# A change to a kernel

A Trainium2 kernel in Tile. Each change is traced through the code before it is run; then its result is given, and at the end why.

## The inputs

From the reference program:

~~~python
D_MODEL = 1024
BATCH = 1
SEQ = 512
DEPTH = 1
GRID_W = 64
CTX_LEN = 256
N_Q_HEADS = 8
N_KV_HEADS = 2
HEAD_DIM = 64
GROUP = N_Q_HEADS // N_KV_HEADS
ATTN_DIM = N_Q_HEADS * HEAD_DIM
KV_DIM = N_KV_HEADS * HEAD_DIM
CONV_DIM = D_MODEL - ATTN_DIM
MIX_DIM = ATTN_DIM + CONV_DIM
CONV_K = 3
OFF_K = ATTN_DIM
OFF_V = OFF_K + KV_DIM
OFF_B = OFF_V + KV_DIM
OFF_C = OFF_B + CONV_DIM
OFF_U = OFF_C + CONV_DIM
MIX_IN_DIM = OFF_U + CONV_DIM
D_FF = 2816
N_MOD = 9
ROPE_THETA = 10000.0
Q_BLOCK = 128
ATTN_SCALE = HEAD_DIM ** -0.5
EPS = 1e-6
D_MIX = D_MODEL
RET_HEADS = 4
RET_WIDTH = D_MIX // 2
RET_DK = RET_WIDTH // RET_HEADS
RET_DV = RET_WIDTH // RET_HEADS
GLA_HEADS = 4
GLA_WIDTH = D_MIX - RET_WIDTH
GLA_DV = GLA_WIDTH // GLA_HEADS
GLA_DK = GLA_DV // 2
GLA_RANK = 16
GLA_GATE_NORM = 16.0
CHUNK = 64
ROPE_BASE = 10000.0
N_KEYS = 128
N_EXPERTS = N_KEYS * N_KEYS
PEER_HEADS = 8
PEER_TOPK = 16
PEER_DQ = 256
PEER_BLOCK = 128
N_MOD_2 = 6
IN_COLS = sum(IN_SIZES)
def setup_inputs(seed=0):
    out = dict(first_inputs(seed))
    for name, value in second_inputs(seed + 1).items():
        if name != "x":
            out[name + "_2"] = value
    return out
def setup_inputs(seed=0):
    import zlib
    import numpy as np
    out = dict(_drawn_inputs(seed))
    spreads = {}
    factors = {'norm_ffn1': 4.836,
     'q_norm': 8.0,
     'k_norm': 8.0,
     'attn_out_norm': 3.888,
     'conv_out_norm': 3.896,
     'norm_ffn2': 5.283,
     'norm1_w_2': 5.11,
     'norm2_w_2': 4.561,
     'gla_gk_bias_f_2': 7.121,
     'gla_gk_bias_b_2': 7.716,
     'norm_f_w_2': 2.837}
    for name, (base, spread) in spreads.items():
        noise = np.random.default_rng([zlib.crc32(name.encode()), seed]).standard_normal(out[name].shape)
        drawn = base * np.exp(spread * noise) if base else spread * noise
        out[name] = __import__('jax').numpy.asarray(drawn.astype(out[name].dtype))
    for name, factor in factors.items():
        out[name] = (out[name] * factor).astype(out[name].dtype)
    return out
~~~

## The kernel

This version passes the check below. Parts that the changes do not touch are left out, as marked.

~~~python
from contextlib import ExitStack
import numpy as np
import concourse.bass as bass
import concourse.tile as tile
from concourse import mybir
F32 = mybir.dt.float32
F16 = mybir.dt.float16
U32 = mybir.dt.uint32
I32 = mybir.dt.int32
AF = mybir.ActivationFunctionType
ALU = mybir.AluOpType
AX = mybir.AxisListType.X
MUL, ADD, SUB = ALU.mult, ALU.add, ALU.subtract
P = 128
D = 1024
KT = 8
T = 512
NT = 4
TC = 256
DFF = 2816
NJ = 22
EPS = 1e-6
NEG = -3.0e38
WS = 64.0
AS = 0.125
US = 4.0
GS = 16.0
GPAT = "DPDP"
# ... lines 29 to 48 left out
    def rope(nf):
        inv = (f(10000.0) ** (-np.arange(nf, dtype=f) / f(nf))).astype(f)
        ang = np.concatenate([row[:, None] * inv, col[:, None] * inv], 1).astype(f)
        return [a.reshape(NT, P, 2 * nf).transpose(1, 0, 2).reshape(P, -1).astype(f) for a in (np.cos(ang), np.sin(ang))]
# ... lines 53 to 62 left out
class Rot:
    def __init__(self, items):
        self.items, self.i = items, 0
    def __call__(self):
        r = self.items[self.i % len(self.items)]
        self.i += 1
        return r
def shp(ap, shape):
    if len(shape) == 1:
        return ap
    names = "abcde"[:len(shape)]
    return ap.rearrange(f"p ({' '.join(names)}) -> p {' '.join(names)}", **dict(zip(names, shape)))
class Buf:
    def __init__(self, ap, off, n):
        self.ap, self.off, self.n = ap, off, n
    def f(self, *shape, at=0):
        n = int(np.prod(shape))
        assert at + n <= self.n
        return shp(self.ap[:, at:at + n], shape)
    def h(self, *shape, at=0):
        n = int(np.prod(shape))
        assert at % 2 == 0 and n % 2 == 0 and at + n <= 2 * self.n
        return shp(self.ap[:, at // 2:(at + n) // 2].bitcast(F16), shape)
    def u(self, *shape, at=0):
        n = int(np.prod(shape))
        return shp(self.ap[:, at:at + n].bitcast(U32), shape)
NARENA = 51900
def build(tc, A, cst, coff, out, stop=None, dbg=None):
# ... lines 91 to 93 left out
    sb = es.enter_context(tc.tile_pool(name="sb", bufs=1))
    psp = es.enter_context(tc.tile_pool(name="psp", bufs=1, space=bass.MemoryType.PSUM))
    drp = es.enter_context(tc.tile_pool(name="drp", bufs=1, space=bass.MemoryType.DRAM))
    es.enter_context(tc.manual_schedule())
    es.enter_context(nc.allow_non_contiguous_dma(reason="strided weight tiles"))
    V, S, G, PE, SP = nc.vector, nc.scalar, nc.gpsimd, nc.tensor, nc.sync
    arena = sb.tile([P, NARENA], F32, name="arena")
    holes = [(0, NARENA)]
    def al(n, top=False):
        n = -(-n // 8) * 8
        for i in (range(len(holes) - 1, -1, -1) if top else range(len(holes))):
            o, m = holes[i]
            if m >= n:
                if top:
                    holes[i] = (o, m - n)
                    b = Buf(arena[:, o + m - n:o + m], o + m - n, n)
                else:
                    holes[i] = (o + n, m - n)
                    b = Buf(arena[:, o:o + n], o, n)
                if holes[i][1] == 0:
                    holes.pop(i)
                return b
        raise MemoryError(f"arena: {n} wanted, {holes}")
    def fr(*bs):
        for b in bs:
            holes.append((b.off, b.n))
        holes.sort()
        i = 0
        while i + 1 < len(holes):
            if holes[i][0] + holes[i][1] == holes[i + 1][0]:
                holes[i] = (holes[i][0], holes[i][1] + holes[i + 1][1])
                holes.pop(i + 1)
            else:
                i += 1
    def room(n):
        return any(m >= n for _, m in holes)
    banks = [psp.tile([P, 512], F32, name=f"bank{i}") for i in range(8)]
    def checkpoint(name, ap):
        if dbg is not None and name in dbg:
            n = ap.shape[1:]
            o = dbg[name][:ap.shape[0], :int(np.prod(n))]
            if len(n) > 1:
                o = shp(o, tuple(n))
            G.dma_start(o, ap)
        if stop == name:
            raise Stop
    def mm(o, l, r, start=True, stop=True):
        PE.matmul(o, l, r, start=start, stop=stop)
    def tr(o, i):
        PE.transpose(o, i, (ident if i.dtype == F32 else ident16)[:i.shape[0], :i.shape[0]])
    def mm3(o, ws, xs, first=True, last=True):
        n = len(ws)
        for k in range(n):
            (wh, wl), (xh, xl) = ws[k], xs[k]
            mm(o, wh, xh, first and k == 0, False)
            mm(o, wh, xl, False, False)
            mm(o, wl, xh, False, last and k == n - 1)
    def act(o, i, f=AF.Copy, **kw):
        S.activation(o, i, f, **kw)
    flip = [0]
    def copy(o, i):
        flip[0] ^= 1
        if flip[0]:
            act(o, i)
        else:
            V.tensor_copy(o, i)
    def stt(o, a, s, b, op0, op1):
        V.scalar_tensor_tensor(o, a, s, b, op0=op0, op1=op1)
    def tt(o, a, b, op, e=None):
        (e or V).tensor_tensor(o, a, b, op=op)
    def tsc(o, a, s, op, s2=None, op2=None, e=None):
        if op2 is None:
            (e or V).tensor_scalar(o, a, s, None, op0=op)
        else:
            (e or V).tensor_scalar(o, a, s, s2, op0=op, op1=op2)
    W4 = {k: v[0] for k, v in A.items() if len(v.shape) == 4}
    W = {k: (v[0] if len(v.shape) == 3 and v.shape[0] == 1 else v) for k, v in A.items()}
    def cdma(o, key, eng=None):
        a, n = coff[key]
        (eng or S).dma_start(o, cst[:, a:a + n])
    NSTG, NRAW, NSPL = 2, 2, 5
    stg_free = [al(2048) for _ in range(NSTG)]
    raw_free = [al(2048) for _ in range(NRAW)]
    spl_free = [al(2048) for _ in range(NSPL)]
    q_load, q_raw, q_split = [], [], []
    staged, ready = {}, {}
    def pump_load():
        while q_load and stg_free:
            key, fn = q_load.pop(0)
            staged[key] = stg_free.pop(0)
            fn(staged[key])
            q_split.append(key)
        while q_raw and raw_free:
            key, fn = q_raw.pop(0)
            staged[key] = raw_free.pop(0)
            fn(staged[key])
    info = {}
    def pump_split(n=99):
        pump_load()
        while q_split and spl_free and n > 0:
            key = q_split.pop(0)
            b, s = staged.pop(key), spl_free.pop(0)
            m, sc_ = info[key]
            hi, lo = s.h(m), s.h(m, at=s.n)
            for c in range(0, m, 1024):
                e = min(c + 1024, m)
                act(hi[:, c:e], b.f(m)[:, c:e], scale=sc_)
                stt(lo[:, c:e], b.f(m)[:, c:e], sc_, hi[:, c:e], MUL, SUB)
            ready[key] = s
            stg_free.append(b)
            pump_load()
            n -= 1
    def need(key):
        while key not in ready:
            before = len(ready)
            pump_split(1)
            assert len(ready) > before, (key, q_split[:3], len(spl_free), len(stg_free), list(staged))
        return ready[key]
    def need_raw(key):
        pump_load()
        return staged[key]
    def done_raw(key):
        raw_free.append(staged.pop(key))
        pump_load()
    def done(key):
        spl_free.append(ready.pop(key))
    def ring(lst, n, size=2048):
        while len(lst) > n:
            fr(lst.pop())
        while len(lst) < n:
            lst.append(al(size))
    def wload(key, w, r0, nk, c0, ncol, raw=False, scale=WS):
        src = w[r0:r0 + nk * P, c0:c0 + ncol].rearrange("(k p) c -> p k c", p=P)
        info[key] = (nk * ncol, scale)
        (q_raw if raw else q_load).append((key, lambda b: SP.dma_start(b.f(nk, ncol), src)))
    def wk(b, nk, ncol, c0, n=P):
        h, l = b.h(nk, ncol), b.h(nk, ncol, at=2048)
        return [(h[:, k, c0:c0 + n], l[:, k, c0:c0 + n]) for k in range(nk)]
    small = lambda n: al(n).f(n)
    ident, ones, iota = small(P), small(P), small(P)
    ident16 = al(64).h(P)
    vec, mods, mods2, sc, eps, mcol = small(256), small(144), small(96), small(32), small(8)[:, 0:1], small(64)
    rst = al(768).f(768)
    tmpb = [al(512) for _ in range(3)]
    tmps = [b.f(512) for b in tmpb]
    tmp = Rot(tmps)
    m3 = mods.rearrange("p (n j) -> p n j", j=2)
    m23 = mods2.rearrange("p (n j) -> p n j", j=2)
    mcv = mcol.rearrange("p (a k) -> p a k", k=8)
# ... lines 243 to 245 left out
    vi, r = {}, [0, 0]
    def vrow(t, name, ap, n):
        S.dma_start(rows[t][r[t]:r[t] + n, :], ap)
        vi[name] = 128 * t + r[t]
        r[t] += n
# ... lines 251 to 261 left out
    b_xt, b_ct = al(4096), al(2048)
    xtok, ctok = b_xt.f(NT, D), b_ct.f(2, D)
    SP.dma_start(xtok, A["x"][0].rearrange("(a p) d -> p a d", p=P))
    SP.dma_start(ctok, A["ctx"][0].rearrange("(a p) d -> p a d", p=P))
    vrow(1, "b_mod", r8b(A["b_mod_2"]), 48)
    vrow(1, "final_norm", r8(A["final_norm"]), 8)
    vrow(1, "norm1", r8b(A["norm1_w_2"]), 8)
# ... lines 269 to 280 left out
    cols = lambda name, n: vec[:, vi[name]:vi[name] + n]
    scv = sc.rearrange("p (k j) -> p k j", j=4)
    act(sc.rearrange("p (k j) -> p j k", j=4), vec[:, 0:32].rearrange("p (j k) -> p j k", j=4), AF.Silu)
    for n in range(8):
        wload(("ada", n), W["w_ada"], 0, KT, 256 * n, 256, raw=True)
    rest = [("ada", n) for n in range(8, 36)] + [("mod", n) for n in range(24)]
    moditems = list(rest)
    def put_mod():
        if rest:
            kind, n = rest.pop(0)
            wload((kind, n), W["w_ada"] if kind == "ada" else W["w_mod_2"], 0, KT, 256 * n, 256, raw=True)
    for ch in range(11):
        for g in range(2):
            wload(("f1", ch, g), W["w_ffn1_in"], 0, KT, DFF * g + 256 * ch, 256)
            put_mod()
    for n in range(8):
        for hh in range(2):
            wload(("f1o", n, hh), W["w_ffn1_out"], 11 * P * hh, 11, P * n, P)
            put_mod()
            put_mod()
    b_x, b_c = al(4096), al(2048)
    xT, cT = b_x.f(KT, T), b_c.f(KT, TC)
    pump_load()
    bk = Rot(banks)
    for k in range(KT):
        b = bk()
        for a in range(NT):
            tr(b[:, P * a:P * a + P], xtok[:, a, P * k:P * k + P])
        copy(xT[:, k, :], b)
    for k in range(0, KT, 2):
        b = bk()
        for kk in range(2):
            for a in range(2):
                tr(b[:, 256 * kk + P * a:256 * kk + P * a + P], ctok[:, a, P * (k + kk):P * (k + kk) + P])
        copy(cT[:, k:k + 2, :], b.rearrange("p (a b) -> p a b", a=2))
    fr(b_xt, b_ct)
    checkpoint("xT", b_x.f(4096))
    def mods_pe(key, dst, bias, pair, b, b2):
        w = need_raw(key).f(KT, 256)
        for k in range(KT):
            mm(b[0:2, 0:256], scv[:, k, 2 * pair:2 * pair + 2], w[:, k, :], k == 0, k == KT - 1)
        done_raw(key)
        t = tmp()
        act(t[0:2, 0:256], b[0:2, 0:256])
        n0 = key[1] * 2
        for q in range(2):
            tr(b2[:, 2 * q:2 * q + 2], t[0:2, P * q:P * q + P])
        V.tensor_tensor(dst[:, n0:n0 + 2, :], b2[:, 0:4].rearrange("p (n j) -> p n j", j=2),
                        vec[:, bias + n0:bias + n0 + 2].unsqueeze(2).to_broadcast([P, 2, 2]), op=ADD)
    for n in range(8):
        mods_pe(("ada", n), m3, vi["b_ada"], 0, banks[n % 4], banks[4 + n % 4])
    checkpoint("mods01", mods[:, 0:32])
    macc = Rot([rst[:, 0:256], rst[:, 256:512], rst[:, 512:768]])
    def mods_dve(key, bank):
        kind, n = key
        ada = kind == "ada"
        both = n < 20 if ada else n < 8
        pair = 0 if ada else 1
        w = need_raw(key).f(KT, 256)
        accs = []
        for j in range(2 if both else 1):
            acc = macc()
            cl = lambda k: scv[:, k, 2 * pair + j:2 * pair + j + 1]
            tsc(acc, w[:, 0, :], cl(0), MUL)
            for k in range(1, KT):
                stt(acc, w[:, k, :], cl(k), acc, MUL, ADD)
            accs.append(acc)
        done_raw(key)
        return (key, accs, bank)
    def mods_fin(item):
        (kind, n), accs, bank = item
        dst, bias = (m3, vi["b_ada"]) if kind == "ada" else (m23, vi["b_mod"])
        na = len(accs)
        for j, acc in enumerate(accs):
            for q in range(2):
                tr(bank[:, 256 * j + P * q:256 * j + P * q + P], acc[:, P * q:P * q + P])
        d = dst[:, 2 * n:2 * n + 2, 0:na]
        V.tensor_reduce(d.rearrange("p n j -> p j n"), bank[:, 0:256 * na].rearrange("p (j n c) -> p j n c", j=na, n=2),
                        axis=AX, op=ADD)
        tt(d, d, vec[:, bias + 2 * n:bias + 2 * n + 2].unsqueeze(2).to_broadcast([P, 2, na]), ADD)
    pend = []
    def mhook(i):
        if pend:
            mods_fin(pend.pop(0))
        if moditems and moditems[0] in staged:
            pend.append(mods_dve(moditems.pop(0), banks[6 + (i & 1)]))
    def sumsq(srcs, bank, N):
        acc = tmps[0][:, :N]
        act(acc, srcs[0], AF.Square)
        for i, s_ in enumerate(srcs[1:]):
            q = tmps[1 + i % 2][:, :N]
            act(q, s_, AF.Square)
            tt(acc, acc, q, ADD)
        mm(bank[:, :N], ones, acc)
    def rstd(bank, N, n, o):
        act(o, bank[:, :N], AF.Sqrt, bias=eps, scale=1.0 / n)
        V.reciprocal(o, o)
    def split(src, hi, lo, add=0.0):
        if isinstance(add, float):
            act(hi, src)
            tt(lo, src, hi, SUB)
        else:
            act(hi, src, AF.Identity, bias=add)
            stt(lo, src, add, hi, ADD, SUB)
    def norm_mod(src, N, bank, r_, g, m, i_sh, i_sc, j, dst, mc):
        sumsq([src[:, k, :] for k in range(KT)], bank, N)
        rstd(bank, N, D, r_)
        stt(mcv[:, mc, :], m[:, 8 * i_sc:8 * i_sc + 8, j], 1.0, cols(g, 8), ADD, MUL)
        for k in range(KT):
            t = tmp()[:, :N]
            stt(t, src[:, k, :], mcv[:, mc, k:k + 1], r_, MUL, MUL)
            split(t, dst[0][:, k, :], dst[1][:, k, :], m[:, 8 * i_sh + k, j:j + 1])
    def hpair(b, n):
        return b.h(KT, n), b.h(KT, n, at=KT * n)
    hk = lambda h, a=None, b=None: [(h[0][:, k, a:b], h[1][:, k, a:b]) for k in range(h[0].shape[1])]
    b_h, b_hc = al(4096), al(2048)
    hx, hc = hpair(b_h, T), hpair(b_hc, TC)
    norm_mod(xT, T, banks[6], rst[:, 0:512], "norm_ffn1", m3, 0, 1, 0, hx, 0)
    norm_mod(cT, TC, banks[7], rst[:, 512:768], "norm_ffn1", m3, 0, 1, 1, hc, 1)
    checkpoint("h1", hx[0])
    checkpoint("h1l", hx[1])
    def ffn(tag, ctx, hook):
        N = 768 if ctx else 512
        acts = [al(N) for _ in range(NJ)]
        sets = Rot([(banks[0], banks[1], banks[2]), (banks[3], banks[4], banks[5])])
        X, C = hk(hx), (hk(hc) if ctx else None)
        for j in range(NJ):
            ch, jj = divmod(j, 2)
            b0, b1, b2 = sets()
            for g, b in ((0, b0), (1, b1)):
                w = wk(need((tag, ch, g)), KT, 256, P * jj)
                mm3(b, w, X)
                if ctx:
                    mm3(b2[:, 256 * g:256 * g + 256], w, C)
                if jj == 1:
                    done((tag, ch, g))
            a = acts[j]
            ah, al_ = a.h(N), a.h(N, at=N)
            t1 = tmp()
            act(t1, b0, AF.Silu, scale=1.0 / WS)
            stt(t1, b1, AS / WS, t1, MUL, MUL)
            split(t1, ah[:, 0:512], al_[:, 0:512])
            if ctx:
                t2 = tmp()[:, 0:256]
                act(t2, b2[:, 0:256], AF.Silu, scale=1.0 / WS)
                stt(t2, b2[:, 256:512], AS / WS, t2, MUL, MUL)
                split(t2, ah[:, 512:768], al_[:, 512:768])
            hook(2 * j)
            pump_split(1)
            hook(2 * j + 1)
            pump_split(1)
        return acts
    def ffn_out(tag, acts, ctx, gx, gc, hook):
        N = 768 if ctx else 512
        sets = Rot([(banks[0], banks[1]), (banks[2], banks[3])])
        A_ = [(a.h(N), a.h(N, at=N)) for a in acts]
        for n in range(KT):
            b0, b1 = sets()
            for hh in range(2):
                w = wk(need((tag, n, hh)), 11, P, 0)
                aa = A_[11 * hh:11 * hh + 11]
                mm3(b0, w, [(h[:, 0:512], l[:, 0:512]) for h, l in aa], hh == 0, hh == 1)
                if ctx:
                    mm3(b1[:, 0:256], w, [(h[:, 512:768], l[:, 512:768]) for h, l in aa], hh == 0, hh == 1)
                done((tag, n, hh))
                hook(2 * n + hh)
                if hh == 0:
                    pump_split(1)
                hook(2 * n + hh)
            stt(xT[:, n, :], b0, gx[:, n:n + 1], xT[:, n, :], MUL, ADD)
            if ctx:
                stt(cT[:, n, :], b1[:, 0:256], gc[:, n:n + 1], cT[:, n, :], MUL, ADD)
            pump_split(1)
        fr(*acts)
    acts = ffn("f1", True, mhook)
    for ch in range(9):
        wload(("mix", ch), W["w_mix_in"], 0, KT, 256 * ch, 256)
    for n in range(4):
        wload(("mixo", n), W["w_mix_out"], 0, KT, 256 * n, 256)
    for ch in range(11):
# ... lines 461 to 463 left out
        for hh in range(2):
            wload(("f2o", n, hh), W["w_ffn2_out"], 11 * P * hh, 11, P * n, P)
    wload(("inc", "lr"), W["w_in_2"], 0, KT, 3584, 32)
    for ch in (2, 3, 4, 5, 9, 10, 11):
        wload(("inc", ch), W["w_in_2"], 0, KT, 256 * ch, 256)
    for ch in (0, 1, 2, 3, 4, 5, 6, 7, "lr", 8, 9, 10, 11, 12, 13):
# ... lines 470 to 477 left out
    HG = 0.5 / (WS * AS)
    tsc(mcv[:, 2:4, :], m3[:, 16:24, :].rearrange("p k j -> p j k"), HG, MUL)
    ffn_out("f1o", acts, True, mcv[:, 2, :], mcv[:, 3, :], mhook)
    while moditems or pend:
        mhook(0)
        mhook(1)
    checkpoint("modsx", m3[:, :, 0])
    checkpoint("mods2", m23[:, :, 0])
# ... lines 486 to 488 left out
    norm_mod(cT, TC, banks[7], rst[:, 512:768], "norm_mix", m3, 3, 4, 1, hc, 1)
    norm_mod(xT, T, banks[6], rst[:, 0:512], "norm_mix", m3, 3, 4, 0, hx, 0)
# ... lines 491 to 496 left out
    IW = 1.0 / WS
    hxk, hck = hk(hx), hk(hc)
    def tokmm(o, h, tt_, w):
        xs = [(a[:, P * tt_:P * tt_ + P], b[:, P * tt_:P * tt_ + P]) for a, b in h]
        mm3(o, xs, w)
    def put_v(st, src):
        vs = src.rearrange("p (g d) -> p g d", g=2)
        act(v2[:, st, :, 1, :], vs, scale=IW)
        stt(v2[:, st, :, 0, :], vs, IW, v2[:, st, :, 1, :], MUL, SUB)
        G.tensor_copy(v2[:, st, :, 2, :], v2[:, st, :, 0, :])
# ... lines 507 to 512 left out
        b, b2 = banks[2 + 2 * (a % 2)], banks[3 + 2 * (a % 2)]
# ... lines 514 to 519 left out
    for ch in range(3):
# ... lines 521 to 528 left out
    bk = Rot([banks[6], banks[7], banks[0], banks[1]])
    for ch in range(3, 9):
# ... lines 531 to 549 left out
    cdma(b_rp.f(128, at=128), "sin1")
# ... lines 551 to 555 left out
    G.tensor_tensor(sq, allqk, allqk, op=MUL)
    V.tensor_reduce(ss, sq, axis=AX, op=ADD)
    act(ss, ss, AF.Sqrt, bias=eps, scale=1.0 / 64)
# ... lines 559 to 581 left out
    for o, n, src in ((0, 2, kct), (2, NT, rof[:, :, 8:10, :])):
# ... lines 583 to 588 left out
    bk = Rot(banks)
# ... lines 590 to 611 left out
        s_ = spair()
# ... lines 613 to 615 left out
        for j, (c0, c1) in enumerate(((0, 512), (512, 768))):
# ... lines 617 to 620 left out
        for j, (c0, c1) in enumerate(((0, 512), (512, 768))):
            act(p[:, c0:c1], s_[j][:, 0:c1 - c0], AF.Exp, bias=n[:, 2:3], accum_out=sums[:, a, h, j:j + 1])
        return p
    def ptrans(h, a, p):
        if a == 0:
            pT[h] = b_pt[h % 2].h(6, 2, T)
        for c in range(2):
            b = ptr()
            for i in range(3):
                tr(b[:, P * i:P * i + P], p[:, P * (3 * c + i):P * (3 * c + i) + P])
            src = b[:, 0:384].rearrange("p (s t) -> p s t", s=3)
            hi = pT[h][:, 3 * c:3 * c + 3, 0, P * a:P * a + P]
            act(hi, src)
            tt(pT[h][:, 3 * c:3 * c + 3, 1, P * a:P * a + P], src, hi, SUB)
    def pv(h):
        g, e = h // 4, h % 2
        b = banks[7]
        for st in range(6):
            lh = v2[:, st, g, 1:3] if e == 0 else v2[:, st, g, 0:2]
            lh = lh.rearrange("p a d -> p (a d)")
            for i in range(2):
                mm(b, lh, pT[h][:, st, i, :], st == 0 and i == 0, st == 5 and i == 1)
        t = tmp()
        m0, x0 = 64 * e, 64 * (1 - e)
        act(t[m0:m0 + 64, :], b[x0:x0 + 64, :])
        tt(oT[m0:m0 + 64, h // 2, :], b[m0:m0 + 64, :], t[m0:m0 + 64, :], ADD)
    prev = None
# ... lines 648 to 653 left out
        prev = (*u, p)
# ... lines 655 to 671 left out
        t, t2 = tmp(), tmp()
# ... lines 673 to 678 left out
    for i, (src, g, bank) in enumerate(((gb, "conv_out", banks[6]), (oT, "attn_out", banks[7]))):
        sumsq([src[:, k, :] for k in range(4)], bank, T)
        rstd(bank, T, 512, rst[:, 0:512])
# ... lines 682 to 687 left out
    tsc(mcv[:, 2, :], m3[:, 40:48, 0], IW, MUL)
    def proj_add(tag, gate, src, hook=lambda n: None):
        bk = Rot(banks[0:4])
        for n in range(4):
            w = need((tag, n))
            for q in range(2):
                b = bk()
                mm3(b, wk(w, KT, 256, P * q), src)
                nn = 2 * n + q
                stt(xT[:, nn, :], b, gate[:, nn:nn + 1], xT[:, nn, :], MUL, ADD)
            done((tag, n))
            pump_split(1)
            hook(n)
# ... lines 701 to 703 left out
    acts = ffn("f2", False, lambda i: None)
    tsc(mcv[:, 2, :], m3[:, 64:72, 0], HG, MUL)
    ffn_out("f2o", acts, False, mcv[:, 2, :], None, lambda i: None)
    checkpoint("x3", b_x.f(4096))
    sumsq([xT[:, k, :] for k in range(KT)], banks[6], T)
    rstd(banks[6], T, D, rst[:, 0:512])
# ... lines 710 to 714 left out
    DK = b_lg.f(8, 8, at=32)
# ... lines 716 to 737 left out
    TM = b_T.f(6 * P)
# ... lines 739 to 743 left out
    GU = b_gu.f(512)
# ... lines 745 to 750 left out
    SR = lambda d, c: bSR[d, c].f(4, P)
    SG = lambda d, c: bSG[d, c].f(2, 256)
    for b in bSG.values():
        G.memset(b.f(512), 0.0)
    def log_decay(h, nt, la, w):
        b_l = al(P)
        L_ = b_l.f(P)
# ... lines 758 to 760 left out
        t1, t2 = tmps[0], tmps[1]
# ... lines 762 to 777 left out
    IN2 = {"rq": (0, 2), "rk": (2, 2), "rv": (4, 2), "rg": (6, 2), "gq": (8, 1), "gk": (9, 1), "gv": (10, 2), "gg": (12, 2)}
    def tokproj(tag, name, h, nt, evac):
        c, n = IN2[name]
        ws = [wk(need((tag, c + i)), KT, 256, 0, 256) for i in range(n)]
        bk = Rot(banks[0:4])
        for a in range(nt):
            b = bk()
            for i in range(n):
                tokmm(b[:, 256 * i:256 * i + 256], h, a, ws[i])
            evac(a, b[:, 0:256 * n])
        for i in range(n):
            done((tag, c + i))
    b_ct, b_c, b_hc = al(2048), al(2048), al(2048)
    ctok, cT, hc = b_ct.f(2, D), b_c.f(KT, TC), hpair(b_hc, TC)
    S.dma_start(ctok, A["ctx_2"][0].rearrange("(a p) d -> p a d", p=P))
    bk = Rot(banks)
    for k in range(0, KT, 2):
        b = bk()
        for kk in range(2):
# ... lines 797 to 802 left out
    RKS = 128.0 ** -0.5
# ... lines 804 to 814 left out
    for d in range(2):
# ... lines 816 to 822 left out
        copy(SR(d, 0 if d == 0 else 3), banks[d].rearrange("p (h v) -> p h v", h=4))
    def diag(d, c, src):
        for a in range(2):
            copy(SG(d, c)[64 * a:64 * a + 64, :, P * a:P * a + P], src[64 * a:64 * a + 64, :, P * a:P * a + P])
# ... lines 827 to 853 left out
    cdma(b_r2.f(256, at=256), "sin2")
    for b_ in (b_rq, b_rk):
        x_ = b_.f(NT, 4, 2, 64)
# ... lines 857 to 867 left out
        x_ = b_.f(NT, 512)
# ... lines 869 to 889 left out
    M = b_M.f(4, P)
    Q = b_Q.f(2, 4, P)
# ... lines 892 to 925 left out
        e, s_ = (t.rearrange("p (h v) -> p h v", h=4) for t in (ef, sf))
        ov = o.rearrange("p (h v) -> p h v", h=4)
        act(s_, ov, AF.Square)
        V.tensor_reduce(st, s_, axis=AX, op=ADD)
        act(st, st, AF.Sqrt, bias=eps, scale=1.0 / P)
# ... lines 931 to 1018 left out
    X = [b.f(2, 2, P) for b in b_X[:2]]
# ... lines 1020 to 1023 left out
        cs = slice(P * c, P * c + P)
# ... lines 1025 to 1060 left out
    b_h = al(4096)
    hx = hpair(b_h, T)
# ... lines 1063 to 1068 left out
        for hh in range(2):
# ... lines 1070 to 1079 left out
    NE, GE = P, 8
    NGR = NE // GE
    ring(spl_free, 2)
    ring(raw_free, 0)
# ... lines 1084 to 1089 left out
    def dn_load():
        e = se[0]
        if e < NE:
            SP.dma_start(b_dn[e % 2].f(D), W["peer_down_2"][P * e:P * e + P, :])
            se[0] += 1
# ... lines 1095 to 1109 left out
    def s_mm():
        e = se[2]
        se[2] += 1
        dt_ = b_DT[e % 2]
        dh, dl = dt_.h(KT, P), dt_.h(KT, P, at=1024)
        b = sbk()
        mm3(b[:, 0:ND], [(dh[:, k], dl[:, k]) for k in range(KT)], Xd)
        sg[e] = al(ND, top=True)
        act(sg[e].f(ND), b[:, 0:ND], AF.Gelu, scale=IW)
    def s_step():
        s_tr()
        s_mm()
    for _ in range(2):
        dn_load()
    NV = NT * 8 * 2 * 16
    b_V, b_I, b_TS, b_PO = al(NV), al(NV), al(NV // 2), al(NV // 2)
    Vt, It = b_V.f(NT, 8, 32), b_I.u(NT, 8, 32)
    TS, PO = b_TS.f(NT, 8, 16), b_PO.u(NT, 8, 16)
# ... lines 1128 to 1131 left out
    def top16(v, i, x):
        V.max(v[:, 0:8], x)
        V.max_index(i[:, 0:8], v[:, 0:8], x)
        V.match_replace(x, v[:, 0:8], x, NEG)
        V.max(v[:, 8:16], x)
        V.max_index(i[:, 8:16], v[:, 8:16], x)
    bgq, cands = [], []
    def bg(n):
        for _ in range(min(n, len(bgq))):
            bgq.pop(0)()
    def second(h, a, cd):
        top16(TS[:, a, h], PO[:, a, h], cd)
    def first(h, a, sv):
        for i in range(2):
            top16(Vt[:, a, h, 16 * i:16 * i + 16], It[:, a, h, 16 * i:16 * i + 16], sv[:, i])
        cd = cr()
        tt(cd.f(16, 16), Vt[:, a, h, 0:16].unsqueeze(2).to_broadcast([P, 16, 16]),
           Vt[:, a, h, 16:32].unsqueeze(1).to_broadcast([P, 16, 16]), ADD, G)
        cands.append((h, a, cd.f(256)))
        if len(cands) > 1:
            second(*cands.pop(0))
# ... lines 1153 to 1165 left out
        for aa in range(2):
# ... lines 1167 to 1230 left out
    gscr = drp.tile([NB, P, P, 32], F32, name="gscr")
# ... lines 1232 to 1235 left out
    def gates_out(b, nb, q):
        Gs = b_Gs[nb % 2].f(P, 32)
        act(Gs[:, :, 4 * q:4 * q + 4], b.rearrange("p (t i) -> p i t", t=4))
        if q == 7:
            SP.dma_start(gscr[nb], Gs)
    def gates(a, hook):
        hkT = b_hkT.f(2, 3, P)[:, a % 2]
        for q in range(32):
# ... lines 1244 to 1262 left out
    def ghook(q):
        if q % 8 == 3 and se[2] < 25:
            s_step()
        if q % 4 == 1:
            pump_split(1)
# ... lines 1268 to 1287 left out
        acc, ac = b_acc.f(D), b_ac.f(P)
        ix = b_ix.ap[:, 0:P].bitcast(I32)
        nr = len(b_row)
        def issue(n):
            if n < 2 * P:
                G.indirect_dma_start(out=b_row[n % nr].f(D), out_offset=None,
                                     in_=W["peer_down_2" if n < P else "peer_up_2"],
                                     in_offset=bass.IndirectOffsetOnAxis(ap=ix[:, n % P:n % P + 1], axis=0))
# ... lines 1296 to 1310 left out
    def step(g, n=1):
        for _ in range(n):
            if next(g, 1):
                return
    b_Gt = [al(4 * ND) for _ in range(2)]
    wt = {}
    def load_gates(gr, hf):
        if gr < NGR:
            SP.dma_start(b_Gt[hf].f(NB, 4, 32),
                         gscr[:, :, GE * gr + 4 * hf:GE * gr + 4 * hf + 4, :].rearrange("b p i t -> p b i t"))
    def w_prep(e):
        if e >= NE:
            return
        gt = b_Gt[e // 4 % 2].f(NB, 4, 32)[:, :, e % 4, :]
        t = tmp()[:, 0:ND]
        stt(t.rearrange("p (b t) -> p b t", t=32), sg[e].f(NB, 32), GS, gt, MUL, MUL)
        wt[e] = (sg[e].h(ND), sg[e].h(ND, at=ND))
        split(t, *wt[e])
        if e % 4 == 3:
            load_gates(e // GE + 1, e // 4 % 2)
# ... lines 1331 to 1365 left out
    for _ in range(2 * P):
# ... lines 1367 to 1394 left out
_INS = ["x", "c", "ctx", "c_ctx", "w_ada", "b_ada", "norm_ffn1", "w_ffn1_in", "w_ffn1_out", "norm_mix", "w_mix_in",
# ... lines 1396 to 1399 left out
def kernel(**inputs):
# ... lines 1401 to 1404 left out
    for name in _INS:
        a = np.ascontiguousarray(inputs[name])
        arrays[f"in_{name}_dram"] = a
        args[name] = nc.dram_tensor(f"in_{name}_dram", a.shape, mybir.dt.from_np(a.dtype), kind="ExternalInput").ap()
    cst, coff = constants()
    arrays["const_dram"] = cst
    cst_ap = nc.dram_tensor("const_dram", cst.shape, F32, kind="ExternalInput").ap()
    out = nc.dram_tensor("out_0_dram", (1, T, D), F32, kind="ExternalOutput").ap()
# ... lines 1413 to 1417 left out
~~~

## The check

Each version is built for the chip and then run in the instruction-level simulator with its race detector on. The run must end, and the outputs must be finite and agree with the reference within bounds. A version can fail by a data race, a semaphore race, a deadlock, NaN or inf, wrong values, a read of memory that it has not written, or a refusal by the build. The simulator fills memory that was never written with NaN and refuses most reads of bytes that still belong to an earlier tile. Tile gives a tile its slot at its first write; tiles of one tag take their slots in the order in which the code first writes them, while other ready work may be reordered; a deadlock over slots is found when the kernel is built.

## Change 1, to the kernel above

~~~diff
--- before.py
+++ after.py
@@ -171,9 +171,9 @@
     def cdma(o, key, eng=None):
         a, n = coff[key]
         (eng or S).dma_start(o, cst[:, a:a + n])
-    NSTG, NRAW, NSPL = 2, 2, 5
+    NSTG, NSPL = 2, 5
     stg_free = [al(2048) for _ in range(NSTG)]
-    raw_free = [al(2048) for _ in range(NRAW)]
+    raw_free = []
     spl_free = [al(2048) for _ in range(NSPL)]
     q_load, q_raw, q_split = [], [], []
     staged, ready = {}, {}
@@ -183,6 +183,7 @@
             staged[key] = stg_free.pop(0)
             fn(staged[key])
             q_split.append(key)
+    def pump_raw():
         while q_raw and raw_free:
             key, fn = q_raw.pop(0)
             staged[key] = raw_free.pop(0)
@@ -210,11 +211,11 @@
             assert len(ready) > before, (key, q_split[:3], len(spl_free), len(stg_free), list(staged))
         return ready[key]
     def need_raw(key):
-        pump_load()
+        pump_raw()
         return staged[key]
     def done_raw(key):
         raw_free.append(staged.pop(key))
-        pump_load()
+        pump_raw()
     def done(key):
         spl_free.append(ready.pop(key))
     def ring(lst, n, size=2048):
@@ -222,10 +223,14 @@
             fr(lst.pop())
         while len(lst) < n:
             lst.append(al(size))
-    def wload(key, w, r0, nk, c0, ncol, raw=False, scale=WS):
+    def wload(key, w, r0, nk, c0, ncol, scale=WS):
         src = w[r0:r0 + nk * P, c0:c0 + ncol].rearrange("(k p) c -> p k c", p=P)
         info[key] = (nk * ncol, scale)
-        (q_raw if raw else q_load).append((key, lambda b: SP.dma_start(b.f(nk, ncol), src)))
+        q_load.append((key, lambda b: SP.dma_start(b.f(nk, ncol), src)))
+    def rload(key, eng):
+        kind, c, h = key
+        src = W["w_ada" if kind == "ada" else "w_mod_2"][512 * h:512 * h + 512, 512 * c:512 * c + 512]
+        q_raw.append((key, lambda b: eng.dma_start(b.f(4, 512), src.rearrange("(k p) c -> p k c", p=P))))
     def wk(b, nk, ncol, c0, n=P):
         h, l = b.h(nk, ncol), b.h(nk, ncol, at=2048)
         return [(h[:, k, c0:c0 + n], l[:, k, c0:c0 + n]) for k in range(nk)]
@@ -261,8 +266,22 @@
     vrow(0, "norm_ffn2", r8b(A["norm_ffn2"]), 8)
     b_xt, b_ct = al(4096), al(2048)
     xtok, ctok = b_xt.f(NT, D), b_ct.f(2, D)
-    SP.dma_start(xtok, A["x"][0].rearrange("(a p) d -> p a d", p=P))
-    SP.dma_start(ctok, A["ctx"][0].rearrange("(a p) d -> p a d", p=P))
+    for hh in range(2):
+        SP.dma_start(xtok[:, 2 * hh:2 * hh + 2], A["x"][0, 256 * hh:256 * hh + 256].rearrange("(a p) d -> p a d", p=P))
+    for ch in range(11):
+        for g in range(2):
+            wload(("f1", ch, g), W["w_ffn1_in"], 0, KT, DFF * g + 256 * ch, 256)
+    for n in range(8):
+        for hh in range(2):
+            wload(("f1o", n, hh), W["w_ffn1_out"], 11 * P * hh, 11, P * n, P)
+    ring(raw_free, 8)
+    for c in (2, 0, 1, 3):
+        if c == 3:
+            pump_load()
+            SP.dma_start(ctok, A["ctx"][0].rearrange("(a p) d -> p a d", p=P))
+        for h in range(2):
+            rload(("ada", c, h), SP)
+        pump_raw()
     vrow(1, "b_mod", r8b(A["b_mod_2"]), 48)
     vrow(1, "final_norm", r8(A["final_norm"]), 8)
     vrow(1, "norm1", r8b(A["norm1_w_2"]), 8)
@@ -281,100 +300,19 @@
     cols = lambda name, n: vec[:, vi[name]:vi[name] + n]
     scv = sc.rearrange("p (k j) -> p k j", j=4)
     act(sc.rearrange("p (k j) -> p j k", j=4), vec[:, 0:32].rearrange("p (j k) -> p j k", j=4), AF.Silu)
-    for n in range(8):
-        wload(("ada", n), W["w_ada"], 0, KT, 256 * n, 256, raw=True)
-    rest = [("ada", n) for n in range(8, 36)] + [("mod", n) for n in range(24)]
-    moditems = list(rest)
-    def put_mod():
-        if rest:
-            kind, n = rest.pop(0)
-            wload((kind, n), W["w_ada"] if kind == "ada" else W["w_mod_2"], 0, KT, 256 * n, 256, raw=True)
-    for ch in range(11):
-        for g in range(2):
-            wload(("f1", ch, g), W["w_ffn1_in"], 0, KT, DFF * g + 256 * ch, 256)
-            put_mod()
-    for n in range(8):
-        for hh in range(2):
-            wload(("f1o", n, hh), W["w_ffn1_out"], 11 * P * hh, 11, P * n, P)
-            put_mod()
-            put_mod()
-    b_x, b_c = al(4096), al(2048)
-    xT, cT = b_x.f(KT, T), b_c.f(KT, TC)
-    pump_load()
-    bk = Rot(banks)
-    for k in range(KT):
-        b = bk()
-        for a in range(NT):
-            tr(b[:, P * a:P * a + P], xtok[:, a, P * k:P * k + P])
-        copy(xT[:, k, :], b)
-    for k in range(0, KT, 2):
-        b = bk()
-        for kk in range(2):
-            for a in range(2):
-                tr(b[:, 256 * kk + P * a:256 * kk + P * a + P], ctok[:, a, P * (k + kk):P * (k + kk) + P])
-        copy(cT[:, k:k + 2, :], b.rearrange("p (a b) -> p a b", a=2))
-    fr(b_xt, b_ct)
-    checkpoint("xT", b_x.f(4096))
-    def mods_pe(key, dst, bias, pair, b, b2):
-        w = need_raw(key).f(KT, 256)
-        for k in range(KT):
-            mm(b[0:2, 0:256], scv[:, k, 2 * pair:2 * pair + 2], w[:, k, :], k == 0, k == KT - 1)
-        done_raw(key)
-        t = tmp()
-        act(t[0:2, 0:256], b[0:2, 0:256])
-        n0 = key[1] * 2
-        for q in range(2):
-            tr(b2[:, 2 * q:2 * q + 2], t[0:2, P * q:P * q + P])
-        V.tensor_tensor(dst[:, n0:n0 + 2, :], b2[:, 0:4].rearrange("p (n j) -> p n j", j=2),
-                        vec[:, bias + n0:bias + n0 + 2].unsqueeze(2).to_broadcast([P, 2, 2]), op=ADD)
-    for n in range(8):
-        mods_pe(("ada", n), m3, vi["b_ada"], 0, banks[n % 4], banks[4 + n % 4])
-    checkpoint("mods01", mods[:, 0:32])
-    macc = Rot([rst[:, 0:256], rst[:, 256:512], rst[:, 512:768]])
-    def mods_dve(key, bank):
-        kind, n = key
-        ada = kind == "ada"
-        both = n < 20 if ada else n < 8
-        pair = 0 if ada else 1
-        w = need_raw(key).f(KT, 256)
-        accs = []
-        for j in range(2 if both else 1):
-            acc = macc()
-            cl = lambda k: scv[:, k, 2 * pair + j:2 * pair + j + 1]
-            tsc(acc, w[:, 0, :], cl(0), MUL)
-            for k in range(1, KT):
-                stt(acc, w[:, k, :], cl(k), acc, MUL, ADD)
-            accs.append(acc)
-        done_raw(key)
-        return (key, accs, bank)
-    def mods_fin(item):
-        (kind, n), accs, bank = item
-        dst, bias = (m3, vi["b_ada"]) if kind == "ada" else (m23, vi["b_mod"])
-        na = len(accs)
-        for j, acc in enumerate(accs):
-            for q in range(2):
-                tr(bank[:, 256 * j + P * q:256 * j + P * q + P], acc[:, P * q:P * q + P])
-        d = dst[:, 2 * n:2 * n + 2, 0:na]
-        V.tensor_reduce(d.rearrange("p n j -> p j n"), bank[:, 0:256 * na].rearrange("p (j n c) -> p j n c", j=na, n=2),
-                        axis=AX, op=ADD)
-        tt(d, d, vec[:, bias + 2 * n:bias + 2 * n + 2].unsqueeze(2).to_broadcast([P, 2, na]), ADD)
-    pend = []
-    def mhook(i):
-        if pend:
-            mods_fin(pend.pop(0))
-        if moditems and moditems[0] in staged:
-            pend.append(mods_dve(moditems.pop(0), banks[6 + (i & 1)]))
-    def sumsq(srcs, bank, N):
-        acc = tmps[0][:, :N]
-        act(acc, srcs[0], AF.Square)
-        for i, s_ in enumerate(srcs[1:]):
-            q = tmps[1 + i % 2][:, :N]
-            act(q, s_, AF.Square)
-            tt(acc, acc, q, ADD)
-        mm(bank[:, :N], ones, acc)
-    def rstd(bank, N, n, o):
-        act(o, bank[:, :N], AF.Sqrt, bias=eps, scale=1.0 / n)
-        V.reciprocal(o, o)
+    XA, XB, XC = slice(0, 256), slice(256, 512), slice(512, 768)
+    def ssq(r_, src, first):
+        if first:
+            act(r_, src, AF.Square)
+        else:
+            t = tmp()[:, :src.shape[-1]]
+            act(t, src, AF.Square)
+            tt(r_, r_, t, ADD)
+    def rstd(r_, n, bank):
+        b = bank[:, :r_.shape[-1]]
+        mm(b, ones, r_)
+        act(r_, b, AF.Sqrt, bias=eps, scale=1.0 / n)
+        V.reciprocal(r_, r_)
     def split(src, hi, lo, add=0.0):
         if isinstance(add, float):
             act(hi, src)
@@ -382,75 +320,197 @@
         else:
             act(hi, src, AF.Identity, bias=add)
             stt(lo, src, add, hi, ADD, SUB)
+    def coef(mc, g, m, i_sc, j):
+        stt(mcv[:, mc, :], m[:, 8 * i_sc:8 * i_sc + 8, j], 1.0, cols(g, 8), ADD, MUL)
+    def modnorm(src, r_, mc, m, i_sh, j, hi, lo):
+        for k in range(KT):
+            t = tmp()[:, :src.shape[-1]]
+            stt(t, src[:, k], mcv[:, mc, k:k + 1], r_, MUL, MUL)
+            split(t, hi[:, k], lo[:, k], m[:, 8 * i_sh + k, j:j + 1])
     def norm_mod(src, N, bank, r_, g, m, i_sh, i_sc, j, dst, mc):
-        sumsq([src[:, k, :] for k in range(KT)], bank, N)
-        rstd(bank, N, D, r_)
-        stt(mcv[:, mc, :], m[:, 8 * i_sc:8 * i_sc + 8, j], 1.0, cols(g, 8), ADD, MUL)
         for k in range(KT):
-            t = tmp()[:, :N]
-            stt(t, src[:, k, :], mcv[:, mc, k:k + 1], r_, MUL, MUL)
-            split(t, dst[0][:, k, :], dst[1][:, k, :], m[:, 8 * i_sh + k, j:j + 1])
+            ssq(r_, src[:, k, :], k == 0)
+        rstd(r_, D, bank)
+        coef(mc, g, m, i_sc, j)
+        modnorm(src, r_, mc, m, i_sh, j, *dst)
     def hpair(b, n):
         return b.h(KT, n), b.h(KT, n, at=KT * n)
-    hk = lambda h, a=None, b=None: [(h[0][:, k, a:b], h[1][:, k, a:b]) for k in range(h[0].shape[1])]
+    hk = lambda h, cs=slice(None): [(h[0][:, k, cs], h[1][:, k, cs]) for k in range(h[0].shape[1])]
+    b_x, b_c = al(4096), al(2048)
+    xT, cT = b_x.f(KT, T), b_c.f(KT, TC)
+    bk = Rot(banks)
+    def to_features(tok, dst):
+        for k in range(0, KT, 2):
+            b = bk()
+            for kk in range(2):
+                for a in range(2):
+                    tr(b[:, 256 * kk + P * a:256 * kk + P * a + P], tok[:, a, P * (k + kk):P * (k + kk) + P])
+            copy(dst[:, k:k + 2], b.rearrange("p (a b) -> p a b", a=2))
+    for hh, cs in ((0, XA), (1, XB)):
+        to_features(xtok[:, 2 * hh:2 * hh + 2], xT[:, :, cs])
+        for k in range(KT):
+            ssq(rst[:, cs], xT[:, k, cs], k == 0)
+    fr(b_xt)
+    checkpoint("xT", b_x.f(4096))
+    items = [("ada", c, h) for c in range(4, 18) for h in range(2)] + [("mod", c, h) for c in range(12) for h in range(2)]
+    b_m1 = al(512)
+    macc = [rst[:, 0:512], b_m1.f(512)]
+    pend = []
+    def mods_of(kind):
+        return (m3, vi["b_ada"]) if kind == "ada" else (m23, vi["b_mod"])
+    def mods_half(key):
+        kind, c, h = key
+        na = 2 if c < (10 if kind == "ada" else 4) else 1
+        w = need_raw(key).f(4, 512)
+        for j in range(na):
+            for k in range(4):
+                cl = scv[:, 4 * h + k, 2 * (kind == "mod") + j:][:, 0:1]
+                if h == 0 and k == 0:
+                    tsc(macc[j], w[:, k], cl, MUL)
+                else:
+                    stt(macc[j], w[:, k], cl, macc[j], MUL, ADD)
+        done_raw(key)
+        if h == 1:
+            pend.append((kind, c, na))
+    def mods_fin(kind, c, na):
+        m, bias = mods_of(kind)
+        d = m[:, 4 * c:4 * c + 4, 0:na]
+        for j in range(na):
+            bank = banks[6 + j]
+            for q in range(4):
+                tr(bank[:, P * q:P * q + P], macc[j][:, P * q:P * q + P])
+            V.tensor_reduce(d[:, :, j], bank.rearrange("p (n c) -> p n c", n=4), axis=AX, op=ADD)
+        tt(d, d, vec[:, bias + 4 * c:bias + 4 * c + 4].unsqueeze(2).to_broadcast([P, 4, na]), ADD)
+    def mhook():
+        if pend:
+            mods_fin(*pend.pop())
+        if items and items[0] in staged:
+            mods_half(items.pop(0))
+    b_m2 = al(1024)
+    macc = [b_m2.f(512), b_m2.f(512, at=512)]
+    for h in range(2):
+        mods_half(("ada", 2, h))
+    for n, c in enumerate((0, 1, 3)):
+        b, b2 = banks[2 * n], banks[2 * n + 1]
+        for k in range(KT):
+            mm(b[0:2], scv[:, k, 0:2], need_raw(("ada", c, k // 4)).f(4, 512)[:, k % 4], k == 0, k == KT - 1)
+        t = tmp()
+        act(t[0:2], b[0:2])
+        for q in range(4):
+            tr(b2[:, 2 * q:2 * q + 2], t[0:2, P * q:P * q + P])
+        tt(m3[:, 4 * c:4 * c + 4, :], b2[:, 0:8].rearrange("p (n j) -> p n j", j=2),
+           vec[:, vi["b_ada"] + 4 * c:vi["b_ada"] + 4 * c + 4].unsqueeze(2).to_broadcast([P, 4, 2]), ADD)
+        if n == 0:
+            mods_fin(*pend.pop())
+            for cs in (XA, XB):
+                rstd(rst[:, cs], D, banks[6])
+            to_features(ctok, cT)
+            for k in range(KT):
+                ssq(rst[:, XC], cT[:, k], k == 0)
+            fr(b_ct)
+            pump_split(2)
+        if n == 1:
+            rstd(rst[:, XC], D, banks[7])
+    fr(b_m2)
+    for c in (0, 1, 3):
+        for h in range(2):
+            done_raw(("ada", c, h))
+    ring(raw_free, 2)
+    for key in items[:36]:
+        rload(key, G)
+    pump_raw()
+    checkpoint("mods01", mods[:, 0:32])
     b_h, b_hc = al(4096), al(2048)
     hx, hc = hpair(b_h, T), hpair(b_hc, TC)
-    norm_mod(xT, T, banks[6], rst[:, 0:512], "norm_ffn1", m3, 0, 1, 0, hx, 0)
-    norm_mod(cT, TC, banks[7], rst[:, 512:768], "norm_ffn1", m3, 0, 1, 1, hc, 1)
+    coef(0, "norm_ffn1", m3, 1, 0)
+    coef(1, "norm_ffn1", m3, 1, 1)
+    for cs in (XA, XB):
+        modnorm(xT[:, :, cs], rst[:, cs], 0, m3, 0, 0, hx[0][:, :, cs], hx[1][:, :, cs])
+    modnorm(cT, rst[:, XC], 1, m3, 0, 1, *hc)
     checkpoint("h1", hx[0])
     checkpoint("h1l", hx[1])
+    macc = [rst[:, 0:512], b_m1.f(512)]
+    def kouter(jobs):
+        for k in range(KT):
+            for o, w, x in jobs:
+                (wh, wl), (xh, xl) = w[k], x[k]
+                mm(o, wh, xh, k == 0, False)
+                mm(o, wh, xl, False, False)
+                mm(o, wl, xh, False, k == KT - 1)
     def ffn(tag, ctx, hook):
         N = 768 if ctx else 512
-        acts = [al(N) for _ in range(NJ)]
+        acts = []
         sets = Rot([(banks[0], banks[1], banks[2]), (banks[3], banks[4], banks[5])])
-        X, C = hk(hx), (hk(hc) if ctx else None)
-        for j in range(NJ):
-            ch, jj = divmod(j, 2)
-            b0, b1, b2 = sets()
-            for g, b in ((0, b0), (1, b1)):
-                w = wk(need((tag, ch, g)), KT, 256, P * jj)
-                mm3(b, w, X)
+        C = hk(hc) if ctx else None
+        for ch in range(11):
+            bs = [sets(), sets()]
+            ws = [[wk(need((tag, ch, g)), KT, 256, P * jj) for g in range(2)] for jj in range(2)]
+            if ch == 0:
+                for cs in (XA, XB):
+                    kouter([(bs[jj][g][:, cs], ws[jj][g], hk(hx, cs)) for jj in range(2) for g in range(2)])
+            for jj in range(2):
+                b0, b1, b2 = bs[jj]
+                for g in range(2):
+                    if ch:
+                        mm3(bs[jj][g], ws[jj][g], hk(hx))
+                    if ctx:
+                        mm3(b2[:, 256 * g:256 * g + 256], ws[jj][g], C)
+                    if jj == 1:
+                        done((tag, ch, g))
+                acts.append(al(N))
+                a = acts[-1]
+                ah, al_ = a.h(N), a.h(N, at=N)
+                t1 = tmp()
+                act(t1, b0, AF.Silu, scale=1.0 / WS)
+                stt(t1, b1, AS / WS, t1, MUL, MUL)
+                split(t1, ah[:, 0:512], al_[:, 0:512])
                 if ctx:
-                    mm3(b2[:, 256 * g:256 * g + 256], w, C)
-                if jj == 1:
-                    done((tag, ch, g))
-            a = acts[j]
-            ah, al_ = a.h(N), a.h(N, at=N)
-            t1 = tmp()
-            act(t1, b0, AF.Silu, scale=1.0 / WS)
-            stt(t1, b1, AS / WS, t1, MUL, MUL)
-            split(t1, ah[:, 0:512], al_[:, 0:512])
-            if ctx:
-                t2 = tmp()[:, 0:256]
-                act(t2, b2[:, 0:256], AF.Silu, scale=1.0 / WS)
-                stt(t2, b2[:, 256:512], AS / WS, t2, MUL, MUL)
-                split(t2, ah[:, 512:768], al_[:, 512:768])
-            hook(2 * j)
-            pump_split(1)
-            hook(2 * j + 1)
-            pump_split(1)
+                    t2 = tmp()[:, 0:256]
+                    act(t2, b2[:, 0:256], AF.Silu, scale=1.0 / WS)
+                    stt(t2, b2[:, 256:512], AS / WS, t2, MUL, MUL)
+                    split(t2, ah[:, 512:768], al_[:, 512:768])
+                pump_split(1)
+                hook()
+                pump_split(1)
         return acts
     def ffn_out(tag, acts, ctx, gx, gc, hook):
         N = 768 if ctx else 512
         sets = Rot([(banks[0], banks[1]), (banks[2], banks[3])])
         A_ = [(a.h(N), a.h(N, at=N)) for a in acts]
-        for n in range(KT):
+        part = lambda hh, cs: [(h[:, cs], l[:, cs]) for h, l in A_[11 * hh:11 * hh + 11]]
+        X_ = slice(0, 512)
+        def evac(n, cs, b):
+            x_, g = (cT[:, n], gc) if cs is XC else (xT[:, n, cs], gx)
+            stt(x_, b, g[:, n:n + 1], x_, MUL, ADD)
+            ssq(rst[:, cs], x_, n == 0)
+        for n in range(KT - 1):
             b0, b1 = sets()
             for hh in range(2):
                 w = wk(need((tag, n, hh)), 11, P, 0)
-                aa = A_[11 * hh:11 * hh + 11]
-                mm3(b0, w, [(h[:, 0:512], l[:, 0:512]) for h, l in aa], hh == 0, hh == 1)
+                mm3(b0, w, part(hh, X_), hh == 0, hh == 1)
                 if ctx:
-                    mm3(b1[:, 0:256], w, [(h[:, 512:768], l[:, 512:768]) for h, l in aa], hh == 0, hh == 1)
+                    mm3(b1[:, 0:256], w, part(hh, XC), hh == 0, hh == 1)
                 done((tag, n, hh))
-                hook(2 * n + hh)
-                if hh == 0:
-                    pump_split(1)
-                hook(2 * n + hh)
-            stt(xT[:, n, :], b0, gx[:, n:n + 1], xT[:, n, :], MUL, ADD)
+                hook()
+                pump_split(1)
+            evac(n, X_, b0)
             if ctx:
-                stt(cT[:, n, :], b1[:, 0:256], gc[:, n:n + 1], cT[:, n, :], MUL, ADD)
+                evac(n, XC, b1[:, 0:256])
             pump_split(1)
+        n = KT - 1
+        ws = [wk(need((tag, n, hh)), 11, P, 0) for hh in range(2)]
+        prev = None
+        for i, cs in enumerate(([XC] if ctx else []) + [XA, XB]):
+            b = banks[4 + i][:, 0:256]
+            for hh in range(2):
+                mm3(b, ws[hh], part(hh, cs), hh == 0, hh == 1)
+                if hh == 0 and prev is not None:
+                    rstd(rst[:, prev], D, banks[7])
+            evac(n, cs, b)
+            prev = cs
+        rstd(rst[:, prev], D, banks[7])
+        for hh in range(2):
+            done((tag, n, hh))
         fr(*acts)
     acts = ffn("f1", True, mhook)
     for ch in range(9):
@@ -477,17 +537,27 @@
         wload(("wq", h), W["peer_w_q_2"], 0, KT, 256 * h, 256)
     HG = 0.5 / (WS * AS)
     tsc(mcv[:, 2:4, :], m3[:, 16:24, :].rearrange("p k j -> p j k"), HG, MUL)
+    if items[0][2]:
+        mods_half(items.pop(0))
+    while pend:
+        mods_fin(*pend.pop())
+    macc = [b_h.f(512), b_h.f(512, at=512)]
     ffn_out("f1o", acts, True, mcv[:, 2, :], mcv[:, 3, :], mhook)
-    while moditems or pend:
-        mhook(0)
-        mhook(1)
+    while len(items) > 16:
+        mhook()
+    ring(raw_free, 0)
+    while pend:
+        mods_fin(*pend.pop())
+    fr(b_m1)
     checkpoint("modsx", m3[:, :, 0])
-    checkpoint("mods2", m23[:, :, 0])
     checkpoint("mods2c", m23[:, 0:16, 1])
     checkpoint("x1", b_x.f(4096))
     checkpoint("c1", b_c.f(2048))
-    norm_mod(cT, TC, banks[7], rst[:, 512:768], "norm_mix", m3, 3, 4, 1, hc, 1)
-    norm_mod(xT, T, banks[6], rst[:, 0:512], "norm_mix", m3, 3, 4, 0, hx, 0)
+    coef(0, "norm_mix", m3, 4, 0)
+    coef(1, "norm_mix", m3, 4, 1)
+    modnorm(cT, rst[:, XC], 1, m3, 3, 1, *hc)
+    for cs in (XA, XB):
+        modnorm(xT[:, :, cs], rst[:, cs], 0, m3, 3, 0, hx[0][:, :, cs], hx[1][:, :, cs])
     b_qk = al(NT * 640 + 256)
     qkt = b_qk.f(NT, 10, 64)
     kct = b_qk.f(2, 2, 64, at=NT * 640)
@@ -677,8 +747,9 @@
     fr(b_cu)
     checkpoint("sc", b_gb.f(2048))
     for i, (src, g, bank) in enumerate(((gb, "conv_out", banks[6]), (oT, "attn_out", banks[7]))):
-        sumsq([src[:, k, :] for k in range(4)], bank, T)
-        rstd(bank, T, 512, rst[:, 0:512])
+        for k in range(4):
+            ssq(rst[:, 0:512], src[:, k], k == 0)
+        rstd(rst[:, 0:512], 512, bank)
         for k in range(4):
             kk = k + 4 * (1 - i)
             t = tmp()
@@ -701,12 +772,20 @@
     proj_add("mixo", mcv[:, 2, :], hxk)
     checkpoint("x2", b_x.f(4096))
     norm_mod(xT, T, banks[6], rst[:, 0:512], "norm_ffn2", m3, 6, 7, 0, hx, 0)
-    acts = ffn("f2", False, lambda i: None)
+    b_m1 = al(512)
+    macc = [b_m1.f(512)]
+    ring(raw_free, 2)
+    for key in items:
+        rload(key, G)
+    acts = ffn("f2", False, mhook)
+    while pend:
+        mods_fin(*pend.pop())
+    ring(raw_free, 0)
+    fr(b_m1)
     tsc(mcv[:, 2, :], m3[:, 64:72, 0], HG, MUL)
-    ffn_out("f2o", acts, False, mcv[:, 2, :], None, lambda i: None)
+    ffn_out("f2o", acts, False, mcv[:, 2, :], None, lambda: None)
     checkpoint("x3", b_x.f(4096))
-    sumsq([xT[:, k, :] for k in range(KT)], banks[6], T)
-    rstd(banks[6], T, D, rst[:, 0:512])
+    checkpoint("mods2", m23[:, :, 0])
     for k in range(KT):
         stt(xT[:, k, :], xT[:, k, :], col("final_norm", k), rst[:, 0:512], MUL, MUL)
     checkpoint("x4", b_x.f(4096))
@@ -1080,7 +1159,6 @@
     NE, GE = P, 8
     NGR = NE // GE
     ring(spl_free, 2)
-    ring(raw_free, 0)
     b_DT = [al(1024) for _ in range(2)]
     b_dn = [al(1024) for _ in range(2)]
     sg, se = {}, [0, 0, 0]
~~~

### Trace

1. Diff, hunk by hunk.
 - Raw ring: `NRAW` goes, `raw_free = []`, and `pump_raw` is split from `pump_load`.
 - `wload` loses `raw`. `rload` is new: half-K chunks `[512, 512]` in 2048-word raw slots.
 - x is loaded in two halves, f1/f1o are queued earlier, raw slots go to 8, and ada chunks 2, 0, 1, 3 load on SP.
 - `sumsq`/`rstd` become `ssq`/`rstd(r_, n, bank)`. `coef` and `modnorm` appear, and `hk` takes a slice.
 - `mods_half`/`mods_fin`/`mhook` use `macc`, `b_m1`, `b_m2` and banks 6 and 7.
 - `ffn` takes both bank sets per chunk, with `kouter` at ch 0. `ffn_out` accumulates squares into `rst` and splits its last column tile.
 - Norms after f1o, before f2 and after f2o are rewired. The late `ring(raw_free, 0)` is dropped.

2. Raw queue, first trips. `ring(raw_free, 8)` gives slots r0..r7. The loop queues (2,0),(2,1),(0,0)...(3,1), eight keys, and `pump_raw()` follows each pair, so all eight are in `staged`. `mods_half(("ada", 2, h))` finds both, and `done_raw` returns r0 and r1. The matmul loop reads chunks 0, 1, 3 by `need_raw(("ada", c, k // 4))`, index `k % 4`, and frees them only after the loop. `ring(raw_free, 2)` pops r7..r2. No KeyError is possible.

3. Do hook counts cover the modulation? `items` holds 28 ada and 24 mod halves, 52. `items[:36]` is queued on G; each `done_raw` pumps the next, so `items[0] in staged` holds at every hook. f1 has 11·2 = 22 hooks: ada chunks 4..14. `items[0][2]` is then 0, and the leftover `pend` is finished. The f1o loop has 7·2 = 14 hooks, total 36: ada 15..17 and mod 0..3. `while len(items) > 16` sees exactly 16 and ends. Sixteen halves remain for f2's 22 hooks.
 Readers: `m3[:, 16:24, :]` needs chunks 4, 5 (done in f1); norm_mix needs 24..39, chunks 6..9; 40:48, 48:64 and 64:72 need 10..17, all done by f1o's end. The context half `m23[:, 0:16, 1]` needs mod 0..3. Every read is covered.

4. `na`: old limits were n<20 and n<8 in 256-column chunks, now c<10 and c<4 in 512. In f2, chunks 4..11 of mod have na=1, so `macc = [b_m1.f(512)]` suffices.

5. Can `macc` be overwritten before its transpose? `mhook` runs `mods_fin` before the next `mods_half`. In f1 `macc[0]` is `rst[:, 0:512]`; the norm's reads of `rst` are issued before. Before f1o, `while pend` empties it, then `macc` moves to `b_h`, whose f1 readers have all been issued and which f1o does not read. f1o's `ssq` may then take `rst`. After f1o `while pend` runs before `modnorm` writes `hx`. The rebinding is seen because `mods_half` closes over build's variable. The orders are program order on tracked arena bytes, which Tile turns into waits.

6. `mods_fin` arithmetic: four transposes fill 512 columns of bank 6+j. Reducing `p (n c)` over c sums partitions, giving four features to `d[:, :, j]`. `4 * c` indexing matches 512-wide chunks. h=0, k=0 starts with `tsc`, and h=1 continues on rows 512..1023 with `scv[:, 4 * h + k, ...]`. Correct.

7. `to_features`: hh=1, k=6: bank columns 256·kk+128·a take tok a, feature tile 6+kk; the copy goes to `dst[:, 6:8]` of columns 256..511. The token is 256·hh+128·a+p, as loaded. `ssq` writes `rst` first by the Square with first=True, so no NaN is read; XC is written by the context loop before its `rstd`.

8. PSUM in `kouter`: jobs use banks 0, 1, 3, 4, one group each, XA finished before XB starts. The Trainium skill says a first matmul clears status bits of the whole bank, not data, so XB's start leaves XA's finished sums intact. Mid trip, ch 5: `mm3` uses whole banks; b2 holds two consecutive column groups, g=0 finished before g=1. Sound.
 `done` comes only at jj=1, after the last matmul on that key is issued; in ch 0 `kouter` came before.

9. Split slots: `need` at one chunk wants two ready of five, taken in queue order. The last `ffn_out` column holds `(7,0)` and `(7,1)`, both at the head. Staging is now pumped only through `pump_split`, which `need` calls. No assertion trips.

10. `ffn_out` last column: banks 4, 5, 6 for XC, XA, XB; `rstd` uses bank 7 between halves, after that slice's eighth `ssq`. Final `rstd` does XB. After f2o `rst[:, 0:512]` is thus ready for the final norm, replacing the removed calls. `cs is XC` is an identity test on the same object. `part` slices 512:768 only when N=768.

11. Space at f1 is near the limit, so it is added. Staging 4096, split 10240, small buffers 3352: 17688 words. Then b_xt/b_ct 6144, eight raw 16384, b_x/b_c 6144: top 46360. After the frees: b_m1 512, raw 4096, b_h/b_hc 6144, acts 16896. Total 17688+6144+512+4096+6144+16896 = 51480 of 51900 words: 205920 of 207600 bytes, 1680 left.
 Do 22 acts of 768 fit the holes? Offsets: b_m1 at 17688; hole 18200..23832 (5632); r0 and r1 to 27928; hole 27928..40216 (12288); b_x/b_c to 46360; tail 5540. b_h takes 4096 of the first, leaving 1536: two acts. b_hc takes 2048 of the second, leaving 10240: thirteen. Tail: seven (5376). 2+13+7 = 22, exact. Lines 243-245, where `rows` comes from, are left out; an arena allocation over 164 words there would break this. The printed lines fit.

12. f2: b_m1, two raws and 22·512 acts, 15872 words, against more than 21900 free less what hidden buffers still hold. Later phases start with 4096 raw words more than before, in a different layout; their lines are left out.

13. Do old signatures survive elsewhere? Printed `hk` callers pass one or two fitting arguments, and `norm_mod` keeps its form. `Xd` is built in left-out lines; a call there with the old `hk(h, a, b)` form would fail the build, but none is printed.

14. Operands: `G.dma_start` into SBUF is legal, `tt` on V reads one PSUM input, and `mm(b[0:2], ...)` is 2×512 fp32, one bank.

15. Weighing: no printed line gives a race, stale read or wrong value. The riskiest new access is `macc` on `rst` and `b_h`, closed by `while pend: mods_fin(*pend.pop())` ahead of each reuse. The remaining danger is a build refusal, from the exact fit in step 11 or a hidden `hk` caller. Forecast: it passes.

Verdict before the run: it passes the check (chance of passing: 66 in 100).

### Result

The version read memory that it had not written, or went out of bounds.

~~~text
RuntimeError: Attempt to read data for sbuf tensor arena_65 (id: 6) accessed memory that's uninitialized
~~~

## Trying a fix

The message says that the run read bytes of `arena_65` (tensor id 6) that nothing had written; it does not name the reader. Change 1 moved the loop over `q_raw` out of `pump_load` into `pump_raw`, whose only printed callers are `need_raw`, `done_raw`, the first ada loop and the line after `items[:36]`. Before f2, `rload` queues the last sixteen halves, mod chunks 4 to 11, with no pump behind it. `mhook` then asks `items[0] in staged`, which is false, so `mods_half` never runs, no `done_raw` pumps, and all 22 hooks do nothing. `m23[:, 16:48, 0]` is never written; its reader is likely in left-out lines. Step 3 counted hooks and missed this. The repair must start the queue after the `rload` loop, as the first two groups do; pumping inside `mhook` would also reach calls that need none.

~~~diff
--- before.py
+++ after.py
@@ -778,4 +778,5 @@
     for key in items:
         rload(key, G)
+    pump_raw()
     acts = ffn("f2", False, mhook)
     while pend:
~~~

Two halves are staged before the first f2 hook, and each `done_raw` stages the next. Sixteen hooks consume the halves, the seventeenth finishes chunk 11, and both raw slots are back before `ring(raw_free, 0)`. Only `macc[0]` and bank 6 are used, since `na` is 1, so f2's banks stay apart. The patch allocates nothing new. The remaining risk is a second fault in left-out later phases; forecast: it passes. Chance of passing: 88 in 100.

The patched version passed the check.

The run confirms the cause: with `pump_raw()` after the f2 `rload` loop the version passes. It does not show which line made the failing read; the try marks its place in left-out lines as likely. The patched version was not run on a chip. The patch cures the fault, adds no order beyond the intended loads and gives up no part of the change. Another place would be inside `mhook`, ahead of its test of `staged`.

## Why change 1 failed

The deciding rule is in the kernel's own code: `rload` merely appends to `q_raw`, and a load is issued, and its key entered in `staged`, only when `pump_raw` runs.

Before the change no batch needed a start of its own. `pump_load` served both queues, and `pump_split` calls it all through `ffn`, so queued raw loads were issued at its next call that found a free slot.

By the code, a chip would be harmed too (not run): those modulation values would be whatever bytes the arena held.

The trace in hindsight. Step 3 went wrong. It derived "`items[0] in staged` holds at every hook" from the first batch, where `pump_raw()` follows the `rload` loop, and then closed f2 with "Sixteen halves remain for f2's 22 hooks" and "Every read is covered." A count of hooks was taken as a count of halves processed.

Listing the callers of `pump_raw` would have exposed the circle: `mhook` calls `mods_half` only for a staged key, and after that point only `mods_half` leads to `pump_raw`. Step 1 even recorded that `pump_raw` was split from `pump_load`, but no step listed what the old combined call had started.

Step 12 visited f2 for space only, and step 15 wrongly left a build refusal as the only remaining danger. Its "no printed line gives a race, stale read or wrong value" was false as well: the printed `rload` loop ahead of f2, with no `pump_raw()` behind it, leaves `m23[:, 16:48, 0]` unwritten. The word total of step 11 recounts correctly. Step 9's "Staging is now pumped only through `pump_split`" overlooks the direct `pump_load()` under `if c == 3:`, which has no part in the failure.

To carry over. When a change splits a queue's start out of a routine that is called everywhere, list the remaining callers and check, for each batch queued, that one of them runs without needing an item of that batch to be staged already.
